# A change to a kernel

A Trainium2 kernel in Tile. Each change is traced through the code before it is run; then its result is given, and at the end why.

## The inputs

From the reference program:

~~~python
D_MODEL = 1024
BATCH = 1
SEQ = 256
DEPTH = 1
N_HEADS = 8
QK_NOPE_DIM = 64
QK_ROPE_DIM = 32
V_HEAD_DIM = 64
Q_LORA_RANK = 384
KV_LORA_RANK = 256
ROPE_BASE = 10000.0
Q_BLOCK = 128
QK_DIM = QK_NOPE_DIM + QK_ROPE_DIM
ATTN_WIDTH = N_HEADS * V_HEAD_DIM
CONV_CHANNELS = 512
CONV_KERNEL = 31
N_GROUPS = 4
EXPERTS_PER_GROUP = 8
TOP_K_IN_GROUP = 2
D_EXPERT = 128
EPS = 1e-6
SPLIT_POINTS = tuple(int(v) for v in np.cumsum([Q_LORA_RANK, KV_LORA_RANK, QK_ROPE_DIM, 2 * CONV_CHANNELS]))
IN_COLS = Q_LORA_RANK + KV_LORA_RANK + QK_ROPE_DIM + 2 * CONV_CHANNELS + 2 * D_MODEL
DEPTH_2 = 2
CHUNK = 64
N_MIXERS = 2
GDN_QK_HEADS = 8
GDN_V_HEADS = 16
GDN_HEAD_DIM = 128
GDN_QK_WIDTH = GDN_QK_HEADS * GDN_HEAD_DIM
GDN_V_WIDTH = GDN_V_HEADS * GDN_HEAD_DIM
GDN_CONV_CH = 2 * GDN_QK_WIDTH + GDN_V_WIDTH
GDN_IN_WIDTH = GDN_CONV_CH + GDN_V_WIDTH + 2 * GDN_V_HEADS
CONV_WIDTH = 4
FOX_HEADS = 16
FOX_HEAD_DIM = 64
FOX_WIDTH = FOX_HEADS * FOX_HEAD_DIM
def setup_inputs(seed=0):
    out = dict(first_inputs(seed))
    for name, value in second_inputs(seed + 1).items():
        if name != "x":
            out[name + "_2"] = value
    return out
def setup_inputs(seed=0):
    import zlib
    import numpy as np
    out = dict(_drawn_inputs(seed))
    spreads = {}
    factors = {'ada_b': 3.096,
     'norm1_g': 8.0,
     'norm2_g': 5.966,
     'q_norm_g': 8.0,
     'kv_norm_g': 8.0,
     'conv_b': 8.0,
     'conv_ln_g': 8.0,
     'conv_ln_b': 8.0,
     'router_group_b': 8.0,
     'router_expert_b': 8.0,
     'final_norm_g': 2.706,
     'ada_b_2': 3.192,
     'a_norm_w_2': 3.118,
     'b_qn_w_2': 8.0,
     'b_kn_w_2': 8.0,
     'b_f_bias_2': 27.64}
    for name, (base, spread) in spreads.items():
        noise = np.random.default_rng([zlib.crc32(name.encode()), seed]).standard_normal(out[name].shape)
        drawn = base * np.exp(spread * noise) if base else spread * noise
        out[name] = __import__('jax').numpy.asarray(drawn.astype(out[name].dtype))
    for name, factor in factors.items():
        out[name] = (out[name] * factor).astype(out[name].dtype)
    return out
~~~

## The kernel

This version passes the check below. Parts that the changes do not touch are left out, as marked.

~~~python
import math
from contextlib import ExitStack
from types import SimpleNamespace
import numpy as np
import concourse.bacc as bacc
import concourse.bass as bass
import concourse.tile as tile
from concourse import mybir
from concourse.bass_utils import run_bass_kernel_spmd
F = mybir.dt.float32
R = mybir.dt.float32r
B16 = mybir.dt.bfloat16
# ... lines 13 to 34 left out
class Feed:
    def __init__(self):
        self.q, self.late, self.sides, self.hook = [], [], [], None
        self.ahead, self.due, self.hold, self.far, self.pops = 4, 0.0, None, False, 1
# ... lines 39 to 68 left out
    def prime(self):
        for j in self.q[:self.ahead]:
# ... lines 71 to 100 left out
    def _todo(self):
        n = self.pops
        for j in self.q[1:self.ahead]:
# ... lines 104 to 130 left out
        while self.q and (j is None or j in self.q):
# ... lines 132 to 136 left out
class Kern:
    def __init__(self, tc, ctx, inp, out, taps=None):
        self.tc, self.nc, self.ctx, self.inp, self.out, self.taps = tc, tc.nc, ctx, inp, out, taps
        self.const = ctx.enter_context(tc.tile_pool(name="const", bufs=1))
        self.wp = ctx.enter_context(tc.tile_pool(name="weights", bufs=1))
        self.sm = ctx.enter_context(tc.tile_pool(name="small", bufs=2))
# ... lines 143 to 146 left out
        self.rg = ctx.enter_context(tc.tile_pool(name="ring", bufs=1))
# ... lines 148 to 154 left out
        if self.taps is None or name not in self.taps:
# ... lines 156 to 165 left out
    def constants(self):
        nc, c = self.nc, self.const
        jp = c.tile([128, 128], F, name="jp")
        nc.gpsimd.iota(jp, pattern=[[1, 128]], base=0, channel_multiplier=-1,
# ... lines 170 to 189 left out
        nc.gpsimd.iota(pid, pattern=[[0, 1]], base=0, channel_multiplier=1)
# ... lines 191 to 200 left out
    def vec_load(self, rows_list):
        nc = self.nc
        n = sum(r.shape[0] for r in rows_list)
        raw = self.sm.tile([n, 128], F, name="vecraw", bufs=2)
        o = 0
        for r in rows_list:
            nc.sync.dma_start(raw[o:o + r.shape[0], :], r)
            o += r.shape[0]
        return raw
    def vec_turn(self, raw, name):
        nc = self.nc
        n = raw.shape[0]
        p = self.ptp()
        nc.tensor.transpose(p[:, :n], raw, self.ident[:n, :n])
# ... lines 215 to 217 left out
    def wdma(self, w2d, k0, kn, n0, n):
        raw = self.wp.tile([128, 2048], F, name="raw", bufs=self.NR)
        v = raw[:, :kn * n].rearrange("p (k n) -> p k n", k=kn)
# ... lines 221 to 230 left out
    def wpieces(self, w2d, ka, kb, n0, n, hl=None):
# ... lines 232 to 242 left out
        def hi(pc, v, ks, i):
            if i == 0:
                kn = pc[1]
                pair = hl() if hl else [self.wp.tile([128, 2048], R, name="hl", bufs=self.NH) for _ in range(2)]
# ... lines 247 to 260 left out
    def gemm_tok_g(self, h, ko, w2d, n0, n, evac, psum=None):
# ... lines 262 to 265 left out
        def body():
            nc, pieces = self.nc, st["pc"]
            hh, hl = h
# ... lines 269 to 276 left out
            for t, (k0, kn, whi, wlo) in order:
                for k in range(kn):
                    kk = k0 + k
                    a = hh[:, kk, t * 128:(t + 1) * 128]
                    b = hl[:, kk, t * 128:(t + 1) * 128]
# ... lines 282 to 296 left out
    def gemm_wide(self, h, ko, w2d, n0, evac, n=256, step=8):
        pts = []
        def make(ka, kb):
# ... lines 300 to 303 left out
            def body():
# ... lines 305 to 307 left out
                hh, hl = h
                (k0, kn, whi, wlo), = st["pc"]
                cost = 0.0
                for t in range(2):
                    for k in range(kn):
                        kk = k0 + k
                        a = hh[:, kk, t * 128:(t + 1) * 128]
                        b = hl[:, kk, t * 128:(t + 1) * 128]
# ... lines 316 to 327 left out
    def gemm_tok_m(self, h, ko, w2d, n0, n, evac, i0, hl=None):
        st = {}
        def load():
            st["pc"], todo = self.wpieces(w2d, 0, ko, n0, n, hl)
# ... lines 332 to 348 left out
    def gemm_parts(self, h, ko, w2d, n0, evac, parts, hl=None):
        st, pts = {}, {}
        def make(i, ts, ka, kb):
            def load():
                if i:
                    return []
                st["pc"], todo = self.wpieces(w2d, 0, ko, n0, 256, hl)
# ... lines 356 to 373 left out
    def gemm_feat_g(self, h, ko, w2d, n0, n, evac):
# ... lines 375 to 378 left out
        def body():
            nc, pieces = self.nc, st["pc"]
            hh, hl = h
            cost = 0.0
            for bp in range(n // 256):
                p = self.pmm().rearrange("p (b t) -> p b t", b=2)
                for b in range(2):
                    c0 = bp * 256 + b * 128
                    for k0, kn, whi, wlo in pieces:
                        for k in range(kn):
# ... lines 389 to 391 left out
                            nc.tensor.matmul(p[:, b, :], wa, hl[:, kk, :], start=False, stop=False)
# ... lines 393 to 411 left out
    def ada_load(self, w2d, ci, early=False, tiles=None):
        wv = w2d.rearrange("(p j) n -> p j n", j=8)
        out = []
        for hf in range(2):
            if tiles:
                raw = tiles(hf) if callable(tiles) else tiles[hf]
            elif early and hf:
                raw = self.wp.tile([128, 2048], F, name="rawh", tag="hl", bufs=self.NH)
            else:
                raw = self.wp.tile([128, 2048], F, name="raw", bufs=self.NR)
            v = raw.rearrange("p (j n) -> p j n", j=4)
# ... lines 423 to 545 left out
    def feat(self, xn, ka, kb, hi, lo, hf, a, b, spare=None):
        self.feat_e([(k0, min(2, kb - k0), self.feat_t(xn, k0, min(2, kb - k0))) for k0 in range(ka, kb, 2)],
                    hi, lo, hf, a, b, spare)
# ... lines 549 to 555 left out
    def feat_e(self, items, hi, lo, hf, a, b, spare=None):
# ... lines 557 to 566 left out
        for k0, kn, p in items:
# ... lines 568 to 575 left out
            f = hf[:, sl, :] if hf is not None else spare[:, k0:k0 + kn, :] if spare is not None else \
# ... lines 577 to 599 left out
    def rope_tables(self, keep, pos):
# ... lines 601 to 604 left out
        for nm, src, n in (("c", pc, 2), ("r", prow, 256)):
            if n == 2:
                hi_i, lo_i = [pool.tile([128, 2], I32, name=f"p{i}") for i in "hl"]
                hi_f, lo_f = [pool.tile([128, 2], F, name=f"pf{i}") for i in "hl"]
# ... lines 609 to 765 left out
    def block1_rest(self, pool, U, x, h, crep, u, ql, kvl, qss, kss, gq, gk, vraw, craw):
# ... lines 767 to 787 left out
        def spare():
            return [self.ring(2 + i, f"hl{i}", R, 2048) for i in range(2)]
        guq = [self.gemm_tok_m(qT, 3, inp["w_uq"][0], 512 * i, 512 - 256 * i, ev_q, 2 * i, None if i else spare)
               for i in range(2)]
        gukv = self.gemm_tok_m(kT, 2, inp["w_ukv"][0], 0, 1024, ev_kv, 0, spare)
# ... lines 793 to 975 left out
        ahead = Job(load, lambda: iter(()), split=False)
        two = [wo(0), wo(1), wc(0), wc(1), self.mods[0], w2(0), w2(1), ahead, w2(2), w2(3)]
        feed.hold = two[0]
        feed.ahead = self.AHEAD
# ... lines 980 to 1021 left out
        feed.ahead = 4
# ... lines 1023 to 1091 left out
    ECYC = ["ex1", "ex2", "ex3", "r0", "r1", "raw", "ex0", "raw", "raw", "raw", "hl", "hl", "hl", "hl", "r2", "r3"]
# ... lines 1093 to 1141 left out
    def ffn3(self, nt, ys, acc, first, last, PT, ns=(0, 1)):
        nc = self.nc
        M = 32 * nt
        for n in ns:
            yh, yl = ys[n]
            for t in range(2):
                w = PT[:M, t * 128:(t + 1) * 128]
                nc.tensor.matmul(acc[t][n], w, yh[:M], start=first, stop=False)
                nc.tensor.matmul(acc[t][n], w, yl[:M], start=False, stop=last)
    def one_hots(self, pool, iota, c0, n, slot, wk, x="x"):
        nc = self.nc
        pw = pool.tile([128, 2, 32], F, name="pw" + x, bufs=1)[:, :, :n]
# ... lines 1154 to 1158 left out
        for t in range(2):
            nc.vector.tensor_scalar(pw[:, t, :], iota[:, :n], rel[:, 0, t:t + 1], wk[0][:, t:t + 1],
                                    op0=OP.is_equal, op1=OP.mult)
            nc.vector.tensor_scalar(tmp[:, t, :], iota[:, :n], rel[:, 1, t:t + 1], wk[1][:, t:t + 1],
# ... lines 1163 to 1181 left out
        nc.vector.tensor_tensor(xs, xs, self.b2s[:, :, None].to_broadcast([128, 8, 32]), OP.add)
    def gather(self, x, pf, xs):
        nc = self.nc
        for j0 in (0, 4):
            p = self.ptp().rearrange("p (j n) -> p j n", j=4)
            for j in range(4):
                for t in range(2):
                    nc.tensor.matmul(p[:, j], x[:, t, j0 + j], pf[:, t], start=t == 0, stop=t == 1)
            for j in range(4):
                a, b = [o[:, j0 + j:j0 + j + 1] for o in (self.a2s, self.b2s)]
                if j % 2:
                    nc.vector.tensor_scalar(xs[:, j0 + j], p[:, j], a, b, op0=OP.mult, op1=OP.add)
                else:
                    nc.scalar.activation(xs[:, j0 + j], p[:, j], AF.Identity, scale=a, bias=b)
    def dyn_index(self, pool, j, tag):
        nc = self.nc
        ind = pool.tile([128, 32], F, name="dind" + tag)
        nc.vector.tensor_scalar(ind, self.obase, float(j), None, op0=OP.is_le)
        i2 = pool.tile([128, 32], F, name="dind2" + tag)
        nc.vector.scalar_tensor_tensor(i2, self.oend, float(j), ind, op0=OP.is_gt, op1=OP.mult)
        r = pool.tile([128, 2], F, name="dr" + tag)
        nc.vector.tensor_mul(ind, i2, self.eio)
        nc.vector.reduce_sum(r[:, 0:1], ind, axis=AX.X)
        nc.vector.reduce_sum(r[:, 1:2], i2, axis=AX.X)
        nc.vector.tensor_scalar(r[:, 0:1], r[:, 0:1], 128.0, self.pidf, op0=OP.mult, op1=OP.add)
        nc.vector.tensor_scalar(r[:, 1:2], r[:, 1:2], -65536.0, 65536.0, op0=OP.mult, op1=OP.add)
        idx = pool.tile([128, 1], I32, name="didx" + tag)
        nc.vector.tensor_add(idx, r[:, 0:1], r[:, 1:2])
        return idx
    def dyn_load(self, idxs, gu, dd):
        nc, inp = self.nc, self.inp
        for d in gu + [dd]:
            nc.gpsimd.memset(d, 0.0)
        gv = inp["expert_w_gate"].rearrange("l g e (p j) f -> (l g e p) (j f)", j=8)
        uv = inp["expert_w_up"].rearrange("l g e (p j) f -> (l g e p) (j f)", j=8)
        dv = inp["expert_w_down"].rearrange("l g e f d -> (l g e f) d")
        for j, idx in enumerate(idxs):
            for dst, src in ((gu[j][:, 0, :], gv), (gu[j][:, 1, :], uv), (dd[:, j, :], dv)):
                nc.gpsimd.indirect_dma_start(out=dst, out_offset=None, in_=src,
                                             in_offset=bass.IndirectOffsetOnAxis(ap=idx[:, 0:1], axis=0),
                                             bounds_check=32 * 128 - 1, oob_is_err=False)
        return gu, [dd[:, j, :] for j in range(len(idxs))]
    def moe_consts(self):
        nc, inp, c = self.nc, self.inp, self.const
        self.g2s = c.tile([128, 8], F, name="g2s")
        nc.sync.dma_start(self.g2s, inp["norm2_g"][0].rearrange("(p j) -> p j", j=8))
        self.rw = c.tile([128, 8, 36], F, name="rw")
        nc.sync.dma_start(self.rw[:, :, 0:32], inp["router_expert_w"][0].rearrange("(k p) n -> p k n", p=128))
        nc.sync.dma_start(self.rw[:, :, 32:36], inp["router_group_w"][0].rearrange("(k p) n -> p k n", p=128))
        self.rb = c.tile([128, 36], F, name="rb")
        nc.sync.dma_start(self.rb[:, 0:32], bcast(inp["router_expert_b"][0], 128))
        nc.sync.dma_start(self.rb[:, 32:36], bcast(inp["router_group_b"][0], 128))
    def moe(self, x):
        nc, tc, inp, feed = self.nc, self.tc, self.inp, self.feed
        with tc.tile_pool(name="p2", bufs=1, reuse_waits="tile") as pool:
            made = {}
            def T(name, *shape, dt=F):
                if name not in made:
                    made[name] = pool.tile([128] + list(shape), dt, name=name)
                return made[name]
            gate = inp["expert_w_gate"].rearrange("l g e (p j) f -> (l g e) p (j f)", j=8)
            up = inp["expert_w_up"].rearrange("l g e (p j) f -> (l g e) p (j f)", j=8)
            down = inp["expert_w_down"].rearrange("l g e f d -> (l g e) f d")
            def etile():
                tag = self.ECYC[cnt[0] % len(self.ECYC)]
                cnt[0] += 1
                return made.pop(tag) if tag in made else ering(tag)
            def ering(tag):
                pl, n = {"raw": (self.wp, self.NR), "hl": (self.wp, self.NH)}.get(
                    tag, (self.rg if tag[0] == "r" else pool, 1))
                return pl.tile([128, 2048], F, name="ew", tag=tag, bufs=n).rearrange("p (a n) -> p a n", a=2)
            cnt = [0]
            loaded, tags = {}, {}
            def eload(i):
                q, s = divmod(i, 6)
                e = etile()
                if s < 4:
                    nc.sync.dma_start(e[:, 0, :], gate[4 * q + s])
                    nc.sync.dma_start(e[:, 1, :], up[4 * q + s])
                else:
# ... lines 1262 to 1273 stand in the diff
            with tc.manual_schedule(engines=MOE_MANUAL):
                def own(name, *shape, dt=F, bufs=1):
                    return [pool.tile([128] + list(shape), dt, name=name, bufs=bufs) for _ in range(bufs)][0]
                pw0, pf0, pt0 = own("pw", 2, 128, bufs=2), own("pf", 2, 128, bufs=2), own("PTs", 256, dt=R, bufs=2)
                own("xs", 8, 128, bufs=2)
                for n in ("eyh", "eyl"):
                    own(n, 512, dt=R, bufs=2)
                own("eys", 512)
                for n in ("esg", "ehid", "ehT"):
                    own(n, 128)
                for n in ("oh1q", "oh1", "e2", "oh2q", "oh2", "so", "wg", "rks"):
                    T(n, 2, 32)
                for t in ("ex0", "ex1", "ex2", "ex3"):
                    made[t] = ering(t)
                self.gt2 = T("gt2r", 1024)
                iota = T("iota", 32)
                feed.add(self.mods[1])
                for i in range(self.EAHEAD):
                    if i == 6:
                        nc.sync.dma_start(self.gt2, bcast(self.gt2d, 128))
                    eload(i)
            nc.gpsimd.iota(iota, pattern=[[1, 32]], base=0, channel_multiplier=0,
                           allow_small_or_imprecise_dtypes=True)
            self.eio = iota[:, 0:32]
            self.xp = T("xp", 2, 8, 128)
            n512 = T("n512", 128, dt=B16)
            nc.vector.tensor_scalar(n512, self.identb, -512.0, None, op0=OP.mult)
            iom = T("iom", 32)
            nc.vector.tensor_scalar(iom, self.eio, -512.0, None, op0=OP.add)
            rev = T("rev", 32)
            nc.vector.tensor_scalar(rev, self.eio, -1.0, 32.0, op0=OP.mult, op1=OP.add)
            with tc.manual_schedule(engines=MOE_MANUAL):
                warm = T("warm", 1)
                nc.gpsimd.memset(warm, 0.0)
                nc.scalar.activation(warm, warm, AF.Exp)
                r = self.rx2 = self.rstd_parts(self.ssq4, 1024)
                lg = T("lg", 2, 36)
                for t in range(2):
                    nc.vector.scalar_tensor_tensor(lg[:, t, :], self.lgp[t], r[:, t:t + 1], self.rb,
                                                   op0=OP.mult, op1=OP.add)
                self.tap("lg", lg)
                def first_max(src, m, n, name, op=OP.is_equal):
                    eq = T(name + "q", 2, n)
                    mr = T(name + "r", 2)
                    for t in range(2):
                        nc.vector.scalar_tensor_tensor(eq[:, t, :], src[:, t, :], m[:, t:t + 1], rev[:, 0:n],
                                                       op0=OP.is_equal, op1=OP.mult)
                    nc.vector.reduce_max(mr, eq, axis=AX.X)
                    oh = T(name, 2, n)
                    nc.vector.tensor_tensor(oh, rev[:, None, 0:n].to_broadcast([128, 2, n]),
                                            mr[:, :, None].to_broadcast([128, 2, n]), op)
                    return oh
                gl = lg[:, :, 32:36]
                gm = T("gm", 2)
                nc.vector.reduce_max(gm, gl, axis=AX.X)
                ge = T("ge", 2, 4)
                nc.vector.tensor_tensor(ge, gl, gm[:, :, None].to_broadcast([128, 2, 4]), OP.subtract)
                nc.scalar.activation(ge, ge, AF.Exp)
                nc.scalar.activation(self.crep2b, self.crep2, AF.Copy)
                for t in range(2):
                    nc.scalar.activation(self.xp[:, t], x[:, t].rearrange("q (p j) -> q j p", j=8), AF.Copy)
                ohg = first_max(gl, gm, 4, "ohg", OP.not_equal)
                lm4 = T("lm", 2, 4, 8)
                nc.vector.scalar_tensor_tensor(lm4, ohg[:, :, :, None].to_broadcast([128, 2, 4, 8]), NEG,
                                               lg[:, :, 0:32].rearrange("p t (g e) -> p t g e", g=4),
                                               op0=OP.mult, op1=OP.add)
                lm = lm4.rearrange("p t g e -> p t (g e)")
                m1 = T("m1", 2)
                nc.vector.reduce_max(m1, lm, axis=AX.X)
                oh1 = first_max(lm, m1, 32, "oh1")
                e2 = T("e2", 2, 32)
                nc.vector.scalar_tensor_tensor(e2, oh1, NEG, lm, op0=OP.mult, op1=OP.add)
                mx2 = T("mx2", 2)
                nc.vector.reduce_max(mx2, e2, axis=AX.X)
                dd = T("dd", 2)
                nc.vector.tensor_sub(dd, mx2, m1)
                nc.scalar.activation(dd, dd, AF.Exp)
                nc.scalar.activation(warm, warm, AF.Silu)
                self.ada_q = nc.gpsimd
                feed.run(100.0)
                self.ada_q = None
                oh2 = first_max(e2, mx2, 32, "oh2")
                mm = T("mm2", 2, 32, dt=B16)
                nc.vector.tensor_add(mm, oh1, oh2)
                prk = self.ptp()
                rk = prk[:, 0:64].rearrange("p (t e) -> p t e", t=2)
                cnt_ = prk[:, 64:96]
                for t in range(2):
                    nc.tensor.matmul(rk[:, t], n512, mm[:, t], start=True, stop=False)
                    if t:
                        nc.tensor.matmul(rk[:, 1], self.onesb, mm[:, 0], start=False, stop=False)
                    nc.tensor.matmul(rk[:, t], self.tribf, mm[:, t], start=False, stop=True)
                self.picks(pf0, pw0, iom, rk, 0)
                gs = T("gs", 2)
                nc.vector.reduce_sum(gs, ge, axis=AX.X)
                den = T("den", 2)
                nc.vector.scalar_tensor_tensor(den, dd, 1.0, gs, op0=OP.add, op1=OP.mult)
                w1 = T("w1", 2)
                nc.vector.reciprocal(w1, den)
                w2 = T("w2", 2)
                nc.vector.tensor_mul(w2, w1, dd)
                wk = [w1, w2]
                wg = T("wg", 2, 32)
                for t in range(2):
                    nc.vector.tensor_scalar(wg[:, t, :], oh1[:, t, :], w1[:, t:t + 1], None, op0=OP.mult)
                    nc.vector.scalar_tensor_tensor(wg[:, t, :], oh2[:, t, :], w2[:, t:t + 1], wg[:, t, :],
                                                   op0=OP.mult, op1=OP.add)
                rks = T("rks", 2, 32)
                nc.vector.tensor_copy(rks, rk)
                rk = rks
                nc.tensor.matmul(cnt_, self.onesb, mm[:, 0], start=True, stop=False)
                nc.tensor.matmul(cnt_, self.onesb, mm[:, 1], start=False, stop=True)
                def overflow():
                    ci = T("ci", 32, dt=I32)
                    nc.vector.tensor_scalar(ci, cnt_, 31.0, None, op0=OP.add)
                    nc.vector.tensor_scalar(ci, ci, 5, None, op0=OP.arith_shift_right)
                    nov = T("nov", 32)
                    nc.vector.tensor_copy(nov, ci)
                    nc.vector.tensor_scalar(nov, nov, -1.0, 0.0, op0=OP.add, op1=OP.max)
                    cs = [T("csa", 32), T("csb", 32)]
                    nc.vector.tensor_copy(cs[0], nov)
                    for i, sh_ in enumerate((1, 2, 4, 8, 16)):
                        a, b = cs[i % 2], cs[1 - i % 2]
                        nc.vector.tensor_add(b[:, sh_:], a[:, sh_:], a[:, :32 - sh_])
                        nc.vector.tensor_copy(b[:, :sh_], a[:, :sh_])
                    self.oend = cs[1]
                    self.obase = T("obase", 32)
                    nc.vector.tensor_sub(self.obase, self.oend, nov)
                    tot = T("tot", 1, dt=I32)
                    nc.vector.tensor_copy(tot, self.oend[:, 31:32])
                    base = T("base", 32)
                    nc.vector.tensor_scalar(base, self.obase, 32.0, 481.0, op0=OP.mult, op1=OP.add)
                    so = T("so", 2, 32)
                    nc.vector.tensor_tensor(so, rk, base[:, None, :].to_broadcast([128, 2, 32]), OP.add)
                    nc.vector.scalar_tensor_tensor(so, rk, -480.0, so, op0=OP.is_ge, op1=OP.mult)
                    slots = []
                    for i, oh in enumerate((oh1, oh2)):
                        pr_ = T(f"sp{i}", 2, 32)
                        nc.vector.tensor_mul(pr_, oh, so)
                        s_ = T(f"sk{i}", 2)
                        nc.vector.reduce_sum(s_, pr_, axis=AX.X)
# ... lines 1415 to 1421 stand in the diff
        nc.vector.tensor_tensor(pw.rearrange("p t (e s) -> p t e s", e=4),
                                iom[:, None, None, :].to_broadcast([128, 2, 4, 32]),
                                rk[:, :, 4 * q:4 * q + 4, None].to_broadcast([128, 2, 4, 32]), OP.is_equal)
        for t in range(2):
            nc.vector.tensor_scalar(pf[:, t, :], pw[:, t, :], self.rx2[:, t:t + 1], None, op0=OP.mult)
# ... lines 1427 to 1433 stand in the diff
            wslot = pool.tile([128, 9], F, name="wslot")
            order = [0, 1, 2, 3, 8, 4, 5, 6, 7]
            st = {q: {} for q in order}
            xs, hot, late = {}, {}, {}
            def prep(i):
                q = order[i]
                s = st[q]
                if q == 8:
                    xs[8] = pool.tile([128, 8, 32], F, name="xs8", bufs=1)
                    self.gather_few(self.xp, hot[q][1], xs[8])
                else:
                    s["w"] = quad(q)
                if q == 2:
                    gu, dn = [etile()], etile()[:, 0:1, :]
                    st[8]["w"] = self.dyn_load(late["didx"], gu, dn)
                if q < 8:
                    xs[q] = pool.tile([128, 8, 128], F, name="xs", bufs=2)
                    if q:
                        pf = pool.tile([128, 2, 128], F, name="pf", bufs=2)
                        pw = pool.tile([128, 2, 128], F, name="pw", bufs=2)
                        self.picks(pf, pw, iom, rk, q)
                    else:
                        pf, pw, s["PT"] = first
                    self.gather(self.xp, pf, xs[q])
                    self.weighted(pw, wg, q)
                    hot[q] = [pw]
                m = 128 if q < 8 else 32
                if q:
                    s["PT"] = pool.tile([128, 256], R, name="PTs", bufs=2)
                self.slot_side(pool, hot[q][0], 0, m, s["PT"], wslot[:, q:q + 1])
            def s1(i):
                q = order[i]
                s = st[q]
                s["nt"] = 4 if q < 8 else 1
                s["hid"] = self.ffn1(pool, s["nt"], xs[q], 0, s["w"][0], wslot[:, q:q + 1],
                                     groups=[(0, 1), (2, 3)] if i == 8 else None)
            def s2(i):
                s = st[order[i]]
                s["y"] = self.ffn2(pool, s["nt"], s["hT"], s["w"][1])
            def turn(i):
                s = st[order[i]]
                s["hT"] = self.ffn_turn(pool, s["nt"], s["hid"])
            def s3(i, *ns):
                q = order[i]
                s = st[q]
                self.ffn3(s["nt"], s["y"], acc, i == 0, i == 8, s["PT"], ns)
            prep(0)
            tot, late["slots"], late["didx"] = overflow()
            hot[8] = self.one_hots(pool, iota, 0, 32, late["slots"], wk, "8")
            for i in range(9):
                s1(i)
                if i:
                    s3(i - 1, 0)
# ... lines 1487 to 1492 stand in the diff
                if i == 2:
                    rv = nc.values_load(tot[0:1, 0:1], min_val=0, max_val=16)
                    tc.mark_branch_hint_location('spill', 'LikelyTaken', sorted(MANUAL, key=str))
                if i < 8:
                    prep(i + 1)
                if not i:
                    turn(i)
                s2(i)
            s3(8, 0, 1)
    def spill(self, pool, rv, slots, wk, iota, x, acc, spare):
        nc, tc = self.nc, self.tc
        def tiles(j):
            with tc.If(rv > j, label="spill" if j == 1 else None):
                pwx, pfx = self.one_hots(pool, iota, 32 * j, 32, slots, wk)
                gux, dnx = spare()
                dnx = dnx[:, 0:1, :]
                self.dyn_load([self.dyn_index(pool, j, "m")], [gux], dnx)
                wsx = pool.tile([128, 1], F, name="wsx", bufs=1)
                PTx = pool.tile([128, 256], R, name="PTx", bufs=1)
                self.slot_side(pool, pwx, 0, 32, PTx, wsx)
                xsx = pool.tile([128, 8, 32], F, name="xsx", bufs=1)
                self.gather_few(self.xp, pfx, xsx)
                hT = self.ffn_turn(pool, 1, self.ffn1(pool, 1, xsx, 0, [gux], wsx, "x"), "x")
                ys = self.ffn2(pool, 1, hT, [dnx[:, 0, :]], "x")
                self.ffn3(1, ys, acc, False, False, PTx)
                if j < 15:
                    tiles(j + 1)
        tiles(1)
    def join(self, U, acc, x, gf):
        nc = self.nc
        ss = self.sm.tile([128, 2, 2, 2], F, name="jss", bufs=1)
        xg = U("xg", "P0", 2, 1024)
        gf, junk = gf[:, 0:1024], gf[:, 1024:2048].bitcast(B16).rearrange("p (a n) -> p a n", a=2)
        order = [(t, slice(512 * n, 512 * n + 512), n) for n in range(2) for t in range(2)]
        def square(a, t, sl, n):
            nc.scalar.activation(junk[:, a, sl], (xg if a else x)[:, t, sl], AF.Square,
                                 accum_out=ss[:, a, t, n:n + 1])
        for t, sl, n in order:
            nc.vector.tensor_add(x[:, t, sl], acc[t][n], x[:, t, sl])
            if n == 0:
                nc.gpsimd.tensor_tensor(xg[:, t, sl], x[:, t, sl], gf[:, sl], OP.mult)
                square(0, t, sl, n)
        for t, sl, n in order[2:]:
            nc.vector.tensor_mul(xg[:, t, sl], x[:, t, sl], gf[:, sl])
        for a, i in ((1, 0), (0, 2), (1, 1), (1, 2), (1, 3)):
            square(a, *order[i])
        t, sl, n = order[3]
        sq = self.sm.tile([128, 512], F, name="jx", tag="hft", bufs=2)
        nc.vector.tensor_mul(sq, x[:, t, sl], x[:, t, sl])
        nc.vector.reduce_sum(ss[:, 0, t, n:n + 1], sq, axis=AX.X)
        todo = self.feed.q[0].todo
        todo.pop(0)()
        sq = self.sm.tile([128, 2, 2], F, name="jsq", bufs=1)
        nc.vector.tensor_add(sq, ss[:, :, :, 0], ss[:, :, :, 1])
        r = self.sm.tile([128, 2, 2], F, name="jr", bufs=1)
        nc.vector.tensor_scalar(r[:, 0], sq[:, 0], 1.0 / D, EPS, op0=OP.mult, op1=OP.add)
        nc.vector.scalar_tensor_tensor(r[:, 1], r[:, 0], EPS * D, sq[:, 1], op0=OP.mult, op1=OP.add)
        nc.vector.tensor_scalar(r[:, 1], r[:, 1], 1.0 / D, None, op0=OP.mult)
        nc.gpsimd.tensor_tensor(r[:, 1], r[:, 1], self.pexp.to_broadcast([128, 2]), OP.pow)
        xn = U("xn", "P1", 2, 1024)
        for n in range(2):
            sl = slice(512 * n, 512 * n + 512)
            nc.scalar.activation(xn[:, 0, sl], xg[:, 0, sl], AF.Copy, scale=r[:, 1, 0:1])
            nc.vector.tensor_scalar(xn[:, 1, sl], xg[:, 1, sl], r[:, 1, 1:2], None, op0=OP.mult)
        todo.pop(0)()
        nc.gpsimd.tensor_tensor(r[:, 0], r[:, 0], self.pexp.to_broadcast([128, 2]), OP.pow)
        def resid():
            for t in range(2):
                nc.vector.tensor_scalar(x[:, t, :], xg[:, t, :], r[:, 0, t:t + 1], None, op0=OP.mult)
        return xn, resid
    def softplus_g(self, x, t):
        nc = self.nc
        nc.vector.scalar_tensor_tensor(t[0], x, -1.0, x, op0=OP.mult, op1=OP.max)
        nc.scalar.activation(t[1], t[0], AF.Exp, scale=-1.0)
        nc.vector.tensor_scalar(t[3], x, 0.0, None, op0=OP.max)
        yield
        nc.vector.tensor_scalar(t[0], t[1], 2.0, None, op0=OP.add)
        yield
        nc.vector.reciprocal(t[2], t[0])
        yield
# ... lines 1573 to 1585 left out
    def ada2(self, i, j, tiles=None, crep=None):
# ... lines 1587 to 1603 left out
    def block2_setup(self):
# ... lines 1605 to 1619 left out
        raw = self.vec_load([inp["a_conv_w_2"][0].rearrange("t (b c) -> (t b) c", c=128)])
        def turn():
            self.aconv = self.vec_turn(raw, "aconv")
# ... lines 1623 to 1633 left out
    def gdn(self, pool, dram, acc, x):
# ... lines 1635 to 1880 left out
        TX = self.wp.tile([128, 32, 64], F, name="TX", tag="raw", bufs=self.NR)
# ... lines 1882 to 1949 left out
        wk = U("wk", "X1", 4, 4, 128)
        W0, Wd, St, o1 = [wk[:, i] for i in range(4)]
# ... lines 1952 to 2124 left out
    def fox(self, pool, x):
# ... lines 2126 to 2129 left out
        h = [pool.tile([128, 8, 256], R, name="h4" + n, tag="h" + n, bufs=1) for n in "hl"]
# ... lines 2131 to 2166 left out
        of = pool.tile([128, 4, 2, 256], F, name="of", tag="X", bufs=1)
# ... lines 2168 to 2202 left out
        def proj(i, parts, hl=None):
# ... lines 2204 to 2213 left out
            return self.gemm_parts((oh, ol), 8, inp["b_w_out_2"][0], 256 * i, ev, parts, hl)
# ... lines 2215 to 2226 left out
        jc, jd = [proj(i, [((0,), 0, 6), ((0,), 6, 8), ((1,), 0, 8)],
                       lambda t=t: [pool.tile([128, 2048], R, name=n + "w", tag=n, bufs=1) for n in t])
                  for i, t in ((2, ("hh", "hl")), (3, ("qa", "ka")))]
# ... lines 2230 to 2235 left out
        feed.ahead, feed.far = 6, True
# ... lines 2237 to 2247 left out
        self.tiles = tiles
# ... lines 2249 to 2280 left out
~~~

## The check

Each version is built for the chip and then run in the instruction-level simulator with its race detector on. The run must end, and the outputs must be finite and agree with the reference within bounds. A version can fail by a data race, a semaphore race, a deadlock, NaN or inf, wrong values, a read of memory that it has not written, or a refusal by the build. The simulator fills memory that was never written with NaN and refuses most reads of bytes that still belong to an earlier tile. Tile gives a tile its slot at its first write; tiles of one tag take their slots in the order in which the code first writes them, while other ready work may be reordered; a deadlock over slots is found when the kernel is built.

## Change 1, to the kernel above

~~~diff
--- before.py
+++ after.py
@@ -1262,12 +1262,14 @@
                     s2 = 4 * q + 2 * (s - 4)
                     nc.sync.dma_start(e, down[s2:s2 + 2].rearrange("e f d -> f e d"))
                 loaded[i], tags[i] = e, self.ECYC[(cnt[0] - 1) % len(self.ECYC)]
+            def ahead(q):
+                for i in range(6 * q, 6 * q + 6):
+                    if i not in loaded:
+                        eload(i)
             def spare():
                 return [ering(t) for t in [tags[i] for i in range(12, 18) if tags[i] not in ("raw", "hl")][:2]]
             def quad(q):
-                for i in range(6 * q, 6 * q + 6):
-                    if i not in loaded:
-                        eload(i)
+                ahead(q)
                 gu = [loaded[6 * q + s] for s in range(4)]
                 dn = [loaded[6 * q + 4 + s // 2][:, s % 2, :] for s in range(4)]
                 return gu, dn
@@ -1415,7 +1417,7 @@
                         nc.vector.tensor_scalar(s_, s_, -1.0, None, op0=OP.add)
                         slots.append(s_)
                     return tot, slots, [self.dyn_index(pool, 0, "d")]
-                self.moe_loop(pool, x, iota, iom, rk, wg, wk, (pf0, pw0, pt0), overflow, etile, quad, spare)
+                self.moe_loop(pool, x, iota, iom, rk, wg, wk, (pf0, pw0, pt0), overflow, etile, quad, ahead, spare)
         return self.acc
     def picks(self, pf, pw, iom, rk, q):
         nc = self.nc
@@ -1427,7 +1429,7 @@
     def weighted(self, pw, wg, q):
         pv = pw.rearrange("p t (e s) -> p t e s", e=4)
         self.nc.vector.tensor_tensor(pv, pv, wg[:, :, 4 * q:4 * q + 4, None].to_broadcast([128, 2, 4, 32]), OP.mult)
-    def moe_loop(self, pool, x, iota, iom, rk, wg, wk, first, overflow, etile, quad, spare):
+    def moe_loop(self, pool, x, iota, iom, rk, wg, wk, first, overflow, etile, quad, ahead, spare):
         nc, tc, feed = self.nc, self.tc, self.feed
         if True:
             acc = self.acc = [[self.pmm(), self.ptp()] for _ in range(2)]
@@ -1487,6 +1489,7 @@
                     turn(i)
                     s3(i - 1, 1)
                 if i == 3:
+                    ahead(4)
                     self.spill(pool, rv, late["slots"], wk, iota, x, acc, spare)
                 if i in (1, 4):
                     feed.round()
~~~

### Trace

1. The diff, hunk by hunk.
 - Hunk 1 moves the body of `quad` into `ahead(q)`. It loads tiles `6q..6q+5` when absent and touches `cnt`, `loaded`, `tags` and the tags in `ECYC`.
 - Hunks 2 and 3 pass `ahead` through the call and the signature of `moe_loop`, in the same position.
 - Hunk 4 calls `ahead(4)` at `i == 3`, before `self.spill(...)`. It takes six weight tiles, indices 24 to 29, earlier than before.

2. Hunk 1: does `quad` still give the same tiles? `quad` calls `ahead(q)`, then reads `loaded[6 * q + s]`. The `if i not in loaded` guard stops a second load, so a later `quad(4)` reuses what `ahead(4)` loaded. No index changes.

3. Hunks 2 and 3: the call ends `etile, quad, ahead, spare` and so does the signature. The inner `ahead` is defined in `moe`, before the call. Names resolve.

4. Hunk 4: which tags do the tiles take? `etile` uses `self.ECYC[cnt[0] % 16]` and adds one to `cnt`.
 - `EAHEAD` is not shown. Up to 18 early loads, tile `i` has count `i`; with up to 24, the total below is unchanged, since only the position of the two extra calls among the loads moves.
 - Quad 2 is tiles 12 to 17, counts 12 to 17: `hl, hl, r2, r3, ex1, ex2`.
 - In `prep(2)`, after `quad(q)`, `gu, dn = [etile()], etile()[:, 0:1, :]` takes two more counts. With `EAHEAD` at most 18 these are 18 and 19: `ex3, r0`.
 - Quad 3, from `prep(3)` at `i == 2`, is tiles 18 to 23, counts 20 to 25: `r1, raw, ex0, raw, raw, raw`.
 - Quad 4 is tiles 24 to 29, counts 26 to 31: `hl, hl, hl, hl, r2, r3`. So tiles 28 and 29, the two down-projection tiles, take `r2` and `r3`.

5. Which tags does the spill take? `spare()` keeps the tags of tiles 12 to 17 that are not `raw` or `hl`, and the first two: tile 14 is `r2`, tile 15 is `r3`. `ering("r2")` goes to `self.rg` with one buffer (`(self.rg if tag[0] == "r" else pool, 1)`). So the spill and tiles 28 and 29 compete for the same two single slots.

6. Order of first writes before the change. At `i == 3` the spill took `r2` and `r3` after tiles 14 and 15, whose readers are in `s1(2)` (gate/up of quad 2, indices 2 and 3). `quad(4)` came from `prep(5)` at `i == 4`, since `order[4]` is 8 and `order[5]` is 4. Each holder's readers preceded the next writer.

7. Order after the change. At `i == 3`, `ahead(4)` traces `nc.sync.dma_start(e, down[s2:s2 + 2]...)` into `r2` and `r3` first. Then `spill` calls `tiles(1)`, whose `gux, dnx = spare()` makes new `r2` and `r3` tiles. Their first write is `nc.gpsimd.memset(d, 0.0)` in `dyn_load`. It needs the slots of tiles 28 and 29, which are freed only after all their accessors.

8. When are tiles 28 and 29 read? `s["w"][1]` is used by `ffn2` in `s2(5)`, where `order[5] == 4`. That is trip `i == 5`, traced after the whole conditional block.

9. Could the scheduler move that read before the spill? The spill is inside `tc.If(rv > j, ...)`, scheduled as one unit, and the code is under `tc.manual_schedule(engines=MOE_MANUAL)`. The contents of `MOE_MANUAL` are not printed. First writes within one tag keep code order, so the spill's `r2` tile cannot overtake tile 28. Pulling `s2(5)` ahead would need `s1(5)`, `prep(5)` and their two-buffer `xs`, `pf` and `PTs` chains hoisted over the spill block, which the traced order does not offer.

10. Does the branch not being taken save it? The slots are assigned while building, whether or not `rv > 1` at run time, so the wait exists regardless.

11. The `hl` tiles 24 to 27 of quad 4 follow earlier `hl` holders from quads 1 and 2, whose readers are in `s1`/`s2` up to `i == 2`. Those have been traced by then, and the spill takes no `hl` through `spare`. Nothing arises there.

12. Weighing: the one fault is the `r2`/`r3` order of steps 5 to 9. The spill waits for tiles 28 and 29, whose readers sit behind the spill. It holds for every input and should be met while building, as a deadlock over slots.

Verdict before the run: it deadlocks (chance of passing: 5 in 100).

### Result

The version deadlocked.

~~~text
DeadlockException: Deadlock detected!
Tile pw_5455 (needed by I-5456, InstTensorTensor from kernel.py::1424) is waiting for a slot of tag 'pw' (without tag= or offset=, a tile's tag is its name) of pool 'p2' (bufs=2); all of that tag's slots are held by pw_5207, pw_5328.
Tile ew_3511 (needed by I-3496, BassTileConditionalBlock from kernel.py::1508) is waiting for a slot of tag 'r2' of pool 'ring' (bufs=1); all of that tag's slots are held by ew_3492.
If the tiles on a line above must be live at the same time, raise bufs= for their tag or give some of them another tag.
  line 2280, in kernel: with tile.TileContext(nc) as tc:
~~~

## Trying a fix

Steps 5 to 9 found it: ew_3511, needed by the conditional block I-3496, is the spill's tile, and ew_3492, holding the one 'r2' slot, is tile 28. The pw_5455 line likely follows from that stall. The spill needs single slots outside quads 3 and 4: tiles 16 and 17's.

~~~diff
--- before.py
+++ after.py
@@ -1268,5 +1268,5 @@
                         eload(i)
             def spare():
-                return [ering(t) for t in [tags[i] for i in range(12, 18) if tags[i] not in ("raw", "hl")][:2]]
+                return [ering(t) for t in [tags[i] for i in range(12, 18) if tags[i] not in ("raw", "hl")][-2:]]
             def quad(q):
                 ahead(q)
~~~

The filtered list is r2, r3, ex1, ex2, so the spill now takes ex1 and ex2. Tiles 16 and 17 were last read in s2(2), before the block; tiles 30 and 31 take those tags in prep(6), after it. All ering tiles have one shape, so space is unchanged. The remaining risk is the earlier hl order of tiles 24 to 27 against feed.round() at trip 4, whose jobs are not printed. Chance of passing: 85 in 100.

The patched version passed the check.

The passing run confirms that the spill no longer meets a deadlock over slots and that no second fault shows in the check; the patched version was not run on a chip. The patch cures the cycle and keeps the whole early load. The condition "outside quads 3 and 4" is not the right one: the spill needs slots whose earlier holders have all their readers before the block. With `EAHEAD` at most 18, `r1` and `ex0` hold gate and up tiles of quad 3 (tiles 18 and 20), which `s1(3)` reads before the block, so they meet that condition. `ex3` and `r0` are outside both quads but hold the overflow expert's weights, read at trip 4, so they do not. The worry over `feed.round()` did not come true.

## Why change 1 failed

The deciding rule is in the text of the check: tiles of one tag get their first write in code order, so under a tag with one slot the later tile waits for every reader of the earlier one. Before the change, `quad(4)` ran in `prep(5)` at `i == 4`, after the spill. The spill therefore took its two slots first and waited only for readers traced before it.

On a chip. The build stops while the instructions are being ordered, so no program exists and nothing reaches a chip.

On a chip. The build stops while the instructions are being ordered, so no program exists and nothing reaches a chip.

The trace in hindsight. The verdict before the run was right. Steps 4 to 8 decided it: counts 26 to 31, `r2` and `r3` for tiles 28 and 29, and readers at `i == 5` all recount correctly.

Step 9 is too wide where it says that hoisting the "`xs`, `pf` and `PTs` chains" is something "which the traced order does not offer": the picks that write `pw` and `pf` need not stay behind the block. The message shows `pw_5207` and `pw_5328`, with ids far after I-3496, holding slots while the block waits, so some later `prep` work likely did pass the block. The `s2(5)` readers did not, as the deadlock shows.

Step 9 also touched the unprinted `MOE_MANUAL`, and step 4 the unprinted `EAHEAD`; the `r2` line bears out the count. The slots of `hl` in step 11 rest on the unprinted `NH`; the message names no `hl` wait, and the patched version passed with the same early `hl` loads.

To carry over. When a load is moved ahead of a conditional block, count the tag cycle for the moved tiles and compare it with the tags the block itself takes: if the block must wait for a slot whose holder has a reader that cannot be ordered before the block, the build meets a deadlock over slots.
